# A change to a kernel

A Trainium2 kernel in raw Bass. Each change is traced through the code before it is run; then its result is given, and at the end why.

## The inputs

From the reference program:

~~~python
D_MODEL = 1024
BATCH = 1
SEQ = 256
DEPTH = 1
POOL_WINDOWS = (2, 4, 8, 16)
POOL_GROUPS = len(POOL_WINDOWS)
POOL_GROUP_W = 128
POOL_W = POOL_GROUPS * POOL_GROUP_W
GDN_HEADS = 8
GDN_DK = 128
GDN_DV = 128
GDN_W = GDN_HEADS * GDN_DK
GDN_CONV = 4
GDN_CHUNK = 64
N_BRANCH = 2
IN_SPLITS = (POOL_W,
             POOL_W + 3 * GDN_W,
             POOL_W + 4 * GDN_W,
             POOL_W + 4 * GDN_W + GDN_HEADS,
             POOL_W + 4 * GDN_W + 2 * GDN_HEADS)
IN_W = POOL_W + 4 * GDN_W + 2 * GDN_HEADS + N_BRANCH * D_MODEL
N_EXPERTS = 32
TOP_K = 4
EXPERT_HIDDEN = D_MODEL
SWIGLU_LIMIT = 7.0
SWIGLU_ALPHA = 1.702
MOE_BLOCK = 128
RMS_EPS = 1e-6
ADA_INIT_SCALE = 0.5
kernel_name = "hybrid_pool_gdn_moe_adaln"
_drawn_inputs = setup_inputs
def setup_inputs(seed: int = 0) -> dict:
    key = jax.random.key(seed)
    ks = jax.random.split(key, 26)
    L, D = DEPTH, D_MODEL
    nrm = lambda k, shape: jax.random.normal(k, shape, jnp.float32)
    fan = lambda k, shape, fan_in: nrm(k, shape) * fan_in ** -0.5
    dt = jnp.exp(jax.random.uniform(ks[11], (L, GDN_HEADS), jnp.float32,
                                    minval=math.log(1e-3), maxval=math.log(1e-1)))
    return {
        "x": nrm(ks[0], (BATCH, SEQ, D)),
        "c": nrm(ks[1], (BATCH, D)),
        "ada_w": fan(ks[2], (L, D, 6 * D), D) * ADA_INIT_SCALE,
        "ada_b": 0.01 * nrm(ks[3], (L, 6 * D)),
        "norm_mix_g": 1.0 + 0.05 * nrm(ks[4], (L, D)),
        "norm_ffn_g": 1.0 + 0.05 * nrm(ks[5], (L, D)),
        "w_in": fan(ks[6], (L, D, IN_W), D),
        "conv_w": fan(ks[7], (L, GDN_CONV, 3 * GDN_W), GDN_CONV),
        "pool_w": fan(ks[8], (L, POOL_GROUPS, POOL_GROUP_W, POOL_GROUP_W), POOL_GROUP_W),
        "pool_scale": 1.0 + 0.05 * nrm(ks[9], (L, POOL_W)),
        "a_log": jnp.log(jax.random.uniform(ks[10], (L, GDN_HEADS), jnp.float32, minval=1.0, maxval=16.0)),
        "dt_bias": dt + jnp.log(-jnp.expm1(-dt)),
        "gdn_norm_g": 1.0 + 0.05 * nrm(ks[12], (L, GDN_DV)),
        "w_pool_out": fan(ks[13], (L, POOL_W, D), POOL_W),
        "w_gdn_out": fan(ks[14], (L, GDN_W, D), GDN_W),
        "w_out": fan(ks[15], (L, D, D), D),
        "router_w": fan(ks[16], (L, D, N_EXPERTS), D),
        "router_b": 0.01 * nrm(ks[17], (L, N_EXPERTS)),
        "exp_w1": fan(ks[18], (L, N_EXPERTS, D, 2 * EXPERT_HIDDEN), D),
        "exp_b1": 0.01 * nrm(ks[19], (L, N_EXPERTS, 2 * EXPERT_HIDDEN)),
        "exp_w2": fan(ks[20], (L, N_EXPERTS, EXPERT_HIDDEN, D), EXPERT_HIDDEN),
        "exp_b2": 0.01 * nrm(ks[21], (L, N_EXPERTS, D)),
        "final_norm_g": 1.0 + 0.05 * nrm(ks[22], (D,)),
    }
def setup_inputs(seed=0):
    import zlib
    import numpy as np
    out = dict(_drawn_inputs(seed))
    spreads = {}
    factors = {'ada_b': 3.364,
     'norm_mix_g': 3.447,
     'pool_scale': 5.152,
     'a_log': 3.572,
     'gdn_norm_g': 7.455,
     'router_b': 49.232,
     'exp_b1': 64.0,
     'exp_b2': 64.0,
     'norm_ffn_g': 8.0}
    for name, (base, spread) in spreads.items():
        noise = np.random.default_rng([zlib.crc32(name.encode()), seed]).standard_normal(out[name].shape)
        drawn = base * np.exp(spread * noise) if base else spread * noise
        out[name] = __import__('jax').numpy.asarray(drawn.astype(out[name].dtype))
    for name, factor in factors.items():
        out[name] = (out[name] * factor).astype(out[name].dtype)
    return out
~~~

## The kernel

This version passes the check below. Parts that the changes do not touch are left out, as marked.

~~~python
from contextlib import ExitStack
import numpy as np
import concourse.bass as bass
from concourse import mybir
F32 = mybir.dt.float32
I32 = mybir.dt.int32
U32 = mybir.dt.uint32
ALU = mybir.AluOpType
ACT = mybir.ActivationFunctionType
AX = mybir.AxisListType
P = 128
D = 1024
# ... lines 13 to 25 left out
E = 32
TOPK = 4
SLOTS = 64
MAX_BLOCKS = E + TOPK * S // SLOTS
RING = 6
# ... lines 31 to 39 left out
ROW_C = 0
# ... lines 41 to 85 left out
def program(nc, x, c, ada_w, ada_b, norm_mix_g, norm_ffn_g, w_in, conv_w, pool_w, pool_scale, a_log,
            dt_bias, gdn_norm_g, w_pool_out, w_gdn_out, w_out, router_w, router_b, exp_w1, exp_b1,
            exp_w2, exp_b2, final_norm_g, const, out):
    with ExitStack() as ctx:
        ctx.enter_context(nc.allow_non_contiguous_dma(reason="small parameter rows"))
        def sb(name, shape, dt=F32):
            return ctx.enter_context(nc.sbuf_tensor(name, shape, dt))
        def sem(name):
            return ctx.enter_context(nc.semaphore(name))
        ring = sb("ring", [P, RING, KC, CW])
# ... lines 96 to 137 left out
        rows = work[:, 8832:8960]
# ... lines 139 to 171 left out
        b8 = region_z[:, 2:, :].rearrange("p c s -> p (c s)")
        sel = take(T * SLOTS).rearrange("p (t s) -> p t s", t=T)
        wsel = take(T * P).rearrange("p (t a s) -> p t a s", t=T, a=2)
        wselT = take(T * P)
        onehot = take(SLOTS)
        x_nat = take(512)
        xT = take(512).rearrange("p (c a s) -> p c a s", c=4, a=2)
        act_nat = take(512).rearrange("p (b n) -> p b n", b=2)
        actT = take(512).rearrange("p (b c a s) -> p b c a s", b=2, c=2, a=2)
        glu = take(512).rearrange("p (b n) -> p b n", b=2)
        lin = take(512).rearrange("p (b n) -> p b n", b=2)
        sig = take(512).rearrange("p (b n) -> p b n", b=2)
        y_nat = take(512)
        gt2_row = take(512)
        b2_rows = take(512)
        b1_rows = take(1024)
        fin_g = take(D)
        fin = q_of.rearrange("p h s -> p (h s)").rearrange("p (t d) -> p t d", t=T)
        fin_sq = xn2
        gatew_twice = region_z[:, 0, :].rearrange("p (t n) -> p t n", t=T)
        gatewT = b8[:, 1024:1280]
        blocks_row = b8[0:E, 768:896]
        upto = b8[:, 896:928]
        ends = b8[:, 928:960]
        block_cols = b8[:, 960:964]
        counts_e = b8[0:E, 964:966]
        logits = b8[:, 0:64].rearrange("p (t e) -> p t e", t=T)
        idx = b8[:, 96:112].rearrange("p (t n) -> p t n", t=T)
        mask = b8[:, 192:256].rearrange("p (t e) -> p t e", t=T)
        gatew = b8[:, 256:320].rearrange("p (t e) -> p t e", t=T)
        slot_of = b8[:, 320:384].rearrange("p (t e) -> p t e", t=T)
        each4 = b8[:, 1280:1536].rearrange("p (t r e) -> p t r e", t=T, r=TOPK)
        expw = b8[:, 452:468].rearrange("p (t n) -> p t n", t=T)
        bank = [ctx.enter_context(nc.psum_tensor(f"bank{i}", [P, 512], F32)) for i in range(8)]
        def pair(i):
            return bank[i][:, :].rearrange("p (a s) -> p a s", a=2)
        def turned(f):
            return pair((1, 2, 6, 7)[f // 2])[:, f % 2, :]
        def quad(i):
            return bank[i][:, :].rearrange("p (h n) -> p h n", h=HG)
        const_in = sem("const_in")
        rows_in = sem("rows_in")
        c_in = sem("c_in")
        tables_in = sem("tables_in")
        x_in = sem("x_in")
# ... lines 217 to 224 stand in the diff
        used = [sem(f"used{i}") for i in range(RING)]
        vec_chain = sem("vec_chain")
        pe_c = sem("pe_c")
        act_adarow = sem("act_adarow")
        pe_adacol = sem("pe_adacol")
        pe_rows = sem("pe_rows")
        vec_cols = sem("vec_cols")
        vec_eps = sem("vec_eps")
        act_c = sem("act_c")
        act_xsq = sem("act_xsq")
        vec_xn = sem("vec_xn")
        pe_xT = sem("pe_xT")
        vec_adastep = sem("vec_adastep")
        vec_ada = sem("vec_ada")
        pe_ada = sem("pe_ada")
        vec_hT = sem("vec_hT")
        pe_pair = sem("pe_pair")
        vec_pair = sem("vec_pair")
        act_pair = sem("act_pair")
        vec_conv = sem("vec_conv")
        act_silu = sem("act_silu")
        pe_bastrips = sem("pe_bastrips")
        act_bastrips = sem("act_bastrips")
        pe_ba = sem("pe_ba")
        vec_ba = sem("vec_ba")
        act_ba = sem("act_ba")
        vec_pooled = sem("vec_pooled")
        pe_ypool = sem("pe_ypool")
        vec_ypool = sem("vec_ypool")
        pool_sq = sem("pool_sq")
        pe_ssq = sem("pe_ssq")
        act_norm = sem("act_norm")
        vec_rnorm = sem("vec_rnorm")
        pe_norm = sem("pe_norm")
        vec_norm = sem("vec_norm")
        vec_g = sem("vec_g")
        vec_beg = sem("vec_beg")
        pe_g = sem("pe_g")
        vec_diag = sem("vec_diag")
        pe_grow = sem("pe_grow")
        pe_kk = sem("pe_kk")
        vec_darg = sem("vec_darg")
# ... lines 267 to 331 left out
        pe_hu = sem("pe_hu")
# ... lines 333 to 356 left out
        def slot_as(i, c):
            return ring[:, i, :, :].rearrange("p c n -> p (c n)").rearrange("p (c n) -> p c n", c=c)
        chunks = []
        for half in range(2):
            ada = [("ada", cut(ada_w, CW * (half + 2 * i))) for i in range(2)]
            chunks += ada if half else ada + [("qkv", cut(w_in, COL_QKV + CW * i)) for i in range(2)]
        for i in range(4):
            chunks += [("ada2", cut(ada_w, CW * (4 + i))), ("qkv", cut(w_in, COL_QKV + CW * (2 + i)))]
        chunks += [("ada2", cut(ada_w, CW * (8 + i))) for i in range(3)]
        chunks += [("pool", cut(w_in, COL_POOL)), ("ada2", cut(ada_w, CW * 11))]
        chunks += [("gate0", cut(w_in, COL_GATE + CW * i)) for i in range(2)]
        chunks += [("pool_out", w_pool_out[0].rearrange("(c p) n -> p c n", p=P))]
        chunks += [("z", cut(w_in, COL_Z + CW * i)) for i in range(2)]
        chunks += [("gate1", cut(w_in, COL_GATE + D + CW * i)) for i in range(2)]
        chunks += [("gdn_out", cut(w_gdn_out, CW * i)) for i in range(2)]
        chunks += [("w_out", cut(w_out, CW * i)) for i in range(2)]
        parts_of = {"pool_out": 4}
        chunk_no = {}
        for n, (kind, _) in enumerate(chunks):
            chunk_no.setdefault(kind, []).append(n)
        USES = len(chunks) // RING
        assert len(chunks) % RING == 0
        w1_dram = exp_w1.rearrange("l e (p c) n -> (l e) p c n", p=P)
        w2_dram = exp_w2.rearrange("l e (b h p c) n -> (l e) b p h (c n)", b=2, h=2, p=P)
        def w_slot(n, j, k):
            return ring[:, n % RING, k, j * P:(j + 1) * P]
        block = ctx.enter_context(nc.Block())
        def further_blocks(eng, body):
            eng.wait_ge(vec_route, 1)
            last = eng.value_load(blocks_i[0:1, 2 * P + E:2 * P + E + 1], min_val=E - 2, max_val=MAX_BLOCKS - 2) + 1
            with eng.Fori(1, last) as n:
                body(n)
            return last
        def at_least(eng, sem_, value):
            if not isinstance(value, int) or value > 0:
                eng.wait_ge(sem_, value)
        def expert_of(eng, n):
            return eng.value_load(blocks_i[0:1, bass.ds(n, 1)], min_val=0, max_val=E - 1)
        def first_block_of(eng, e):
            return eng.value_load(blocks_i[0:1, bass.ds(e + (2 * P - 1), 1)], min_val=1, max_val=MAX_BLOCKS - 1)
        def start_of(eng, n):
            return eng.value_load(blocks_i[0:1, bass.ds(n + P, 1)], min_val=0, max_val=S - SLOTS)
        @block.sync
        def _(sp):
            sp.dma_start(rows[ROW_C:ROW_C + 8, :], c.rearrange("b (r n) -> (b r) n", n=P)).then_inc(c_in, 16)
            sp.dma_start(consts[:, 0:2 * P + 1], const[:, 0:2 * P + 1]).then_inc(const_in, 16)
            for t in range(T):
                sp.dma_start(xt[:, t, :], x[0, t * P:(t + 1) * P, :]).then_inc(x_in, 16)
            for n, (kind, src) in enumerate(chunks):
                if n >= RING:
                    sp.wait_ge(used[n % RING], n // RING)
                dst = ring[:, n % RING, :, :]
                if kind in parts_of:
                    dst = slot_as(n % RING, parts_of[kind])
                if n in chunk_no["qkv"][:2]:
                    sp.dma_start(dst[:, 0:4, :], src[:, 0:4, :]).then_inc(upper_in[n - 2], 16)
                else:
                    sp.dma_start(dst, src).then_inc(landed[n % RING], 16)
                if n == RING - 1:
                    for m in chunk_no["qkv"][:2]:
                        sp.dma_start(ring[:, m, 4:8, :], chunks[m][1][:, 4:8, :]).then_inc(landed[m], 16)
                if n == RING - 1:
                    sp.dma_start(consts[:, 2 * P + 1:CONST_W], const[:, 2 * P + 1:CONST_W]).then_inc(tables_in, 16)
# ... lines 420 to 431 stand in the diff
                at = slice(i * SLOTS, i * SLOTS + E)
                sp.dma_start(b1_rows[at, :], exp_b1[0][:, i * D:(i + 1) * D]).then_inc(b_in, 16)
                sp.dma_start(b2_rows[at, :], exp_b2[0][:, i * 512:(i + 1) * 512]).then_inc(b_in, 16)
            sp.dma_start(fin_g, final_norm_g.partition_broadcast(P)).then_inc(fin_in, 16)
            sp.wait_ge(vec_route, 1)
            with sp.Fori(1, E - 1) as e:
                stream(e, first_block_of(sp, e))
            stream(E - 1, first_block_of(sp, E - 1))
            for i in range(2 * T):
                cut_ = slice((i % 2) * 512, (i % 2 + 1) * 512)
                sp.wait_ge(vec_out, i + 1)
                sp.dma_start(out[0, (i // 2) * P:(i // 2 + 1) * P, cut_], fin[:, i // 2, cut_]).then_inc(out_done, 16)
            sp.wait_ge(out_done, 16 * 2 * T)
        @block.gpsimd
        def _(pool):
            pool.wait_ge(vec_hT, 1)
            pool.dma_start(pw, pool_w[0].rearrange("g p n -> p g n")).then_inc(early_in, 16)
            for i in range(2):
                pool.dma_start(wba[:, :, 16 * i:16 * i + 16], cut(w_in, COL_BA, 2 * HEADS)).then_inc(early_in, 16)
            pool.dma_start(small[:, 0:8], dt_bias[0].partition_broadcast(P)).then_inc(early_in, 16)
            pool.dma_start(small[:, 8:16], a_log[0].partition_broadcast(P)).then_inc(early_in, 16)
            pool.dma_start(rb[:, :], router_b[0].partition_broadcast(P)).then_inc(early_in, 16)
            pool.dma_start(rw[:, :, :], router_w[0].rearrange("(c p) n -> p c n", p=P)).then_inc(early_in, 16)
            for i in range(8):
                pool.wait_ge(act_silu, i + 1)
                src = qkv[:, 2 * i:2 * i + 2, :].rearrange("p a s -> p (a s)")
                nc.gpsimd.tensor_tensor(sq[:, i, :], src, src, ALU.mult).then_inc(pool_sq, 1)
            for g in range(2):
                for t in range(T):
                    pool.wait_ge(vec_l, 2 * g + t + 1)
                    nc.gpsimd.tensor_tensor(inv[:, t], decay[:, t], over_heads(const_tile("octs")),
                                            ALU.mult).then_inc(pool_off, 1)
                for t in range(T):
                    pool.wait_ge(act_decay, 4 * g + 2 + t + 1)
                    nc.gpsimd.tensor_tensor(decayT[:, t], decayT[:, t], over_heads(const_tile("causal")),
                                            ALU.mult).then_inc(pool_decay, 1)
                for i, s in enumerate(LEVELS):
                    for t in (range(T) if i else (1, 0)):
                        if i:
                            pool.wait_ge(pe_prod, 8 * g + 2 * (i - 1) + t + 1)
                        else:
                            pool.wait_ge(act_lT, 2 * g + 2 - t)
                        nc.gpsimd.tensor_tensor(off[:, t], lT[:, t], over_heads(const_tile(f"off{s}T")),
                                                ALU.mult).then_inc(pool_off, 1)
            pool.wait_ge(vec_w, 2)
            for b in range(4):
# ... lines 478 to 483 left out
        def _(act):
            act.dma_start(rows[ROW_ADA_B:ROW_ADA_B + 48, :],
# ... lines 486 to 489 left out
            for row, src, n in ((ROW_G1, norm_mix_g, 8), (ROW_G2, norm_ffn_g, 8), (ROW_POOL, pool_scale, 4),
                                (ROW_GDN, gdn_norm_g, 1)):
                act.dma_start(rows[row:row + n, :], src.rearrange("l (r n) -> (l r) n", n=P)).then_inc(rows_in, 16)
# ... lines 493 to 502 left out
            for i, n in enumerate(chunk_no["ada"]):
                act.wait_ge(used[n], 1)
# ... lines 505 to 643 left out
            def serve(n, last=False):
# ... lines 645 to 648 left out
                if not last:
# ... lines 650 to 653 left out
                if not last:
# ... lines 655 to 659 left out
            serve(further_blocks(act, serve), last=True)
# ... lines 661 to 665 left out
                                     accum_out=stat[:, 0, i:i + 1]).then_inc(act_fin, 1)
            for t in range(T):
                fin_square(2 * t)
                fin_square(2 * t + 1)
                act.wait_ge(act_fin, 2 * t + 2)
                act.wait_ge(vec_rms, t + 1)
                nc.scalar.activation(small[:, 20 + t:21 + t], stat[:, 0, 2 * t + 1:2 * t + 2], ACT.Sqrt, scale=1.0 / D,
                                     bias=small[:, 18 + t:19 + t]).then_inc(act_rms, 1)
        @block.tensor
        def _(pe):
            def arrived(n):
                pe.wait_ge(landed[n % RING], 16 * (n // RING + 1))
            done_chunk = []
            def free_slot(n):
                done_chunk.append(n)
            def carry(mm):
                if done_chunk:
                    mm.then_inc(used[done_chunk.pop() % RING], 1)
            def project(out_ap, n, j, rhs, kc=KC, w=None):
                for k in range(kc):
                    mm = nc.tensor.matmul(out_ap, w(k) if w else w_slot(n, j, k), rhs[:, k, :],
                                          start=(k == 0), stop=(k == kc - 1))
                    if k == 0:
                        carry(mm)
                return mm
            def ada_rows(i):
                n = chunk_no["ada"][i]
                arrived(n)
                at_least(pe, act_adarow, i)
                for k in range(KC):
                    j = k % 4
                    mm = nc.tensor.matmul(bank[5][32 * j:32 * j + 32, :], c_act[:, k:k + 1].to_broadcast([P, 32]),
                                          ring[:, n, k, :], start=(k < 4), stop=(k >= 4))
                mm.then_inc(used[n], 1)
            def ada_turned(i):
                pe.wait_ge(act_adarow, i + 1)
                if i == 2:
                    pe.wait_ge(vec_hT, 1)
                for f in range(4):
                    mm = nc.tensor.matmul(bank[4][:, 4 * i + f:4 * i + f + 1], ada_row[i % 2][:, f * P:(f + 1) * P],
                                          const_tile("firsts"), start=True, stop=True)
                if i % 2:
                    mm.then_inc(pe_adacol, 1)
            pe.wait_ge(const_in, 16)
            pe.wait_ge(c_in, 16)
            nc.tensor.transpose(bank[7][:, 0:8], rows[ROW_C:ROW_C + 8, :], ident[0:8, 0:8]).then_inc(pe_c, 1)
            def keep_warm(times, b):
                for _ in range(times):
                    nc.tensor.matmul(bank[b][:, 0:P], ident, ident, start=True, stop=True)
            def turn_x_half(half):
                for f in range(4 * half, 4 * half + 4):
                    for t in range(T):
                        mm = nc.tensor.transpose(turned(f)[:, t * P:(t + 1) * P], xt[:, t, f * P:(f + 1) * P], ident)
                mm.then_inc(pe_xT, 1)
            keep_warm(16, 3)
            pe.wait_ge(act_c, 1)
            ada_rows(0)
            pe.wait_ge(vec_xn, 2)
            turn_x_half(0)
            pe.wait_ge(rows_in, 16 * 9)
            nc.tensor.transpose(bank[0][:, 0:ROWS], rows[0:ROWS, :], ident[0:ROWS, 0:ROWS])
            nc.tensor.transpose(bank[0][:, 128:128 + 96], conv_rows[0:96, :], ident[0:96, 0:96]).then_inc(pe_rows, 1)
            ada_turned(0)
            ada_rows(1)
            keep_warm(3, 3)
            ada_turned(1)
            keep_warm(4, 3)
            def ada_columns(n, out_ap):
                pe.wait_ge(vec_ada, n + 1)
                slot = chunk_no["ada2"][n] % RING
                for j in range(4):
                    mm = nc.tensor.matmul(out_ap[:, j:j + 1], ada_sum[:, n % 2, 0, j * P:(j + 1) * P],
                                          ones[:, 0:1], start=True, stop=True)
                    if j == 0:
                        mm.then_inc(used[slot], 1)
                mm.then_inc(pe_ada, 1)
            released = {}
            for i in range(12):
                released[i] = (vec_conv, i + 1)
            for i in range(2):
                released[12 + i] = (vec_pair, i + 1)
            for i in range(4):
                released[14 + i] = (act_pair, i + 1)
            def pair_of(i, n, j, rhs, kc=KC, w=None):
                if i >= 4:
                    pe.wait_ge(*released[i - 4])
                for a in range(2):
# ... lines 753 to 843 left out
            wp = slot_as(n % RING, 4)
# ... lines 845 to 1068 left out
            def mix_out(n, lo=0, hi=KC):
                t, h = n // 2, n % 2
                for k in range(lo, hi):
                    mm = nc.tensor.matmul(bank[4 + n][:, :], region_y[:, k, t * P:(t + 1) * P],
                                          ring[:, chunk_no["w_out"][h] % RING, k, :],
# ... lines 1074 to 1124 left out
            for t in range(T):
                mm = nc.tensor.matmul(bank[5][:, t * E:(t + 1) * E], const_tile("before"), mask[:, t, :],
                                      start=True, stop=(t == 0))
                if t:
                    mm = nc.tensor.matmul(bank[5][:, t * E:(t + 1) * E], ones, mask[:, 0, :], start=False, stop=True)
            mm.then_inc(pe_route, 1)
            pe.wait_ge(act_gt2, 1)
            for t in range(T):
                mm = nc.tensor.matmul(bank[6][0:E, 0:1], mask[:, t, :], ones[:, 0:1], start=(t == 0), stop=(t == 1))
            mm.then_inc(pe_route, 1)
            def gather(m):
                pe.wait_ge(vec_sel, m + 1)
                at_least(pe, act_xT, m)
                for t in range(T):
                    for h in range(2):
                        mm = nc.tensor.matmul(bank[3][h * SLOTS:(h + 1) * SLOTS, :], sel[:, t, :],
                                              h2[:, t, h * 512:(h + 1) * 512], start=(t == 0), stop=(t == T - 1))
                mm.then_inc(pe_gather, 1)
            def turn_x(m):
                pe.wait_ge(act_xnat, m + 1)
                for c in range(4):
                    mm = nc.tensor.transpose(bank[3][:, c * P:(c + 1) * P], x_nat[:, c * P:(c + 1) * P], ident)
                mm.then_inc(pe_xturn, 1)
            def turn_act(n, b):
                pe.wait_ge(vec_act, 2 * n + b + 1)
                for c in range(2):
                    mm = nc.tensor.transpose(bank[b][:, c * P:(c + 1) * P], act_nat[:, b, c * P:(c + 1) * P], ident)
                mm.then_inc(pe_actT, 1)
            def bias(n):
                pe.wait_ge(act_xT, n + 1)
                pe.wait_ge(vec_onehot, n + 1)
                for h in range(2):
                    for b in range(2):
                        nc.tensor.matmul(bank[b][h * SLOTS:(h + 1) * SLOTS, :], onehot[b * SLOTS:b * SLOTS + E, :],
                                         b1_rows[b * SLOTS:b * SLOTS + E, h * 512:(h + 1) * 512],
                                         start=True, stop=False)
            def hidden(n, q, i, b):
                c = 2 * q + i
                for h in range(2):
                    lo = b * D + h * 512
# ... lines 1165 to 1203 stand in the diff
                for t in range(T):
                    for h in range(2):
                        at = slice(h * SLOTS, (h + 1) * SLOTS)
                        mm = nc.tensor.matmul(bank[4 + 2 * t + h][:, :], wselT[at, t * P:(t + 1) * P], y_nat[at, :],
                                              start=False, stop=last, skip_group_check=True)
                    if last:
                        mm.then_inc(pe_moe, 1)
            def biases_out():
                pe.wait_ge(vec_route, 1)
                pe.wait_ge(vec_b2, 2)
                for t in range(T):
                    for h in range(2):
                        at = slice(h * SLOTS, h * SLOTS + E)
                        nc.tensor.matmul(bank[4 + 2 * t + h][:, :], gatewT[at, t * P:(t + 1) * P], b2_rows[at, :],
                                         start=True, stop=False, skip_group_check=True)
            def turn_sel(n):
                pe.wait_ge(vec_wsel, n + 1)
                for t in range(T):
                    mm = nc.tensor.transpose(bank[2][:, t * P:(t + 1) * P],
                                             wsel[:, t].rearrange("p a s -> p (a s)"), ident)
                mm.then_inc(pe_selT, 1)
            def finish_block(n, e=0):
                turn_sel(n)
                turn_act(n, 0)
                turn_x(n + 1)
                turn_act(n, 1)
                pe.wait_ge(act_selT, n + 1)
                w2_chunk(n, 0, e)
                w2_chunk(n, 1, e)
            def serve(n):
                e = expert_of(pe, n)
                bias(n)
                for q in range(4):
                    w1_chunk(n, q, e)
                gather(n + 1)
                combine(n - 1)
                finish_block(n, e)
            def serve_last(n):
                e = E - 1
                bias(n)
                w1_chunk(n, 0, e)
                w1_chunk(n, 1, e)
# ... lines 1246 to 1259 stand in the diff
            pe.wait_ge(vec_blocks, 1)
            nc.tensor.matmul(bank[6][:, 32:32 + E], blocks_row, const_tile("causal")[0:E, 0:E],
                             start=True, stop=True).then_inc(pe_route, 1)
            turn_x(0)
            keep_warm(2, 0)
            pe.wait_ge(b_in, 16 * 4)
            bias(0)
            w1_chunk(0, 0)
            pe.wait_ge(vec_blocks, 2)
            for i in range(2):
                mm = nc.tensor.transpose(bank[6][0:1, 64 + i * P:64 + (i + 1) * P], block_cols[:, i:i + 1], ident)
            mm.then_inc(pe_route, 1)
            w1_chunk(0, 1)
            pe.wait_ge(vec_gatew, 1)
            for t in range(T):
                mm = nc.tensor.transpose(bank[2][:, t * P:(t + 1) * P], gatew_twice[:, t, :], ident)
            mm.then_inc(pe_route, 1)
            w1_chunk(0, 2)
            w1_chunk(0, 3)
            gather(1)
            biases_out()
            finish_block(0)
            n_last = further_blocks(pe, serve)
            serve_last(n_last)
            combine(n_last, last=True)
        @block.vector
        def _(dve):
            chain = [0]
            def link(*steps):
                for ins in steps:
                    chain[0] += 1
                    ins.then_inc(vec_chain, 1)
                dve.wait_ge(vec_chain, chain[0])
            tt, ts, stt = nc.vector.tensor_tensor, nc.vector.tensor_scalar, nc.vector.scalar_tensor_tensor
            copy, recip = nc.vector.tensor_copy, nc.vector.reciprocal
            nc.vector.memset(small[:, 16:17], EPS).then_inc(vec_eps, 1)
            dve.wait_ge(act_xsq, 3)
            link(recip(stat[:, 0, 2:4], stat[:, 0, 2:4]))
            for t in range(T):
                ts(xt[:, t, :], xt[:, t, :], stat[:, 0, 2 + t:3 + t], None, ALU.mult).then_inc(vec_xn, 1)
            dve.wait_ge(pe_rows, 1)
            copy(cols[:, :], bank[0][:, 0:ROWS]).then_inc(vec_cols, 1)
            copy(conv_cols[:, :, :], bank[0][:, 128:128 + 96].rearrange("p (j b) -> p j b", j=TAPS)).then_inc(vec_cols, 1)
            dve.wait_ge(vec_cols, 2)
            def ada_sums(n, place):
                dve.wait_ge(landed[place % RING], 16 * (place // RING + 1))
                if n > 1:
                    dve.wait_ge(pe_ada, n - 1)
                w = ring[:, place % RING, :, :]
# ... lines 1309 to 1331 left out
            for i in range(12):
                dve.wait_ge(pe_pair, i + 1)
                src = pair(i % 4)
                for j in range(TAPS - 1, -1, -1):
                    shift = TAPS - 1 - j
                    steps = []
                    for a in range(2):
                        f = 2 * i + a
                        w = conv_cols[:, j, f:f + 1]
                        if shift == 0:
                            steps.append(ts(qkv[:, f, :], src[:, a, :], w, None, ALU.mult))
                        else:
                            steps.append(stt(qkv[:, f, shift:S], src[:, a, 0:S - shift], w, qkv[:, f, shift:S],
# ... lines 1345 to 1363 left out
            src, held = u_pool, (pool_a, pool_b)
            for i in range(4):
                dst, w = held[i % 2], 2 ** i
                link(tt(dst[:, i:4, w:S], src[:, i:4, w:S], src[:, i:4, 0:S - w], ALU.add),
                     copy(dst[:, i:4, 0:w], src[:, i:4, 0:w]))
                src = dst
# ... lines 1370 to 1372 left out
            for i, w in enumerate(WINDOWS):
                src = held[i % 2]
                link(tt(pool_b[:, i, 0:16], src[:, i, 0:16], counts[:, i, :], ALU.mult),
                     stt(pool_b[:, i, 16:S], src[:, i, 16:S], 1.0 / w, u_pool[:, i, 16:S], ALU.mult, ALU.subtract))
# ... lines 1377 to 1428 left out
            for g in range(2):
# ... lines 1430 to 1488 left out
                for i, s in enumerate(LEVELS):
                    for t in range(T):
# ... lines 1491 to 1494 left out
                        elif 2 * s == HALF:
# ... lines 1496 to 1581 left out
                             slot_of[:, t, bass.ds(e, 1)], None, ALU.is_equal)
                ins.then_inc(vec_sel, 1)
            def mark(e):
                ts(onehot, ones[:, 0:SLOTS], const_tile("expert")[:, bass.ds(e, 1)], None, ALU.mult)\
                    .then_inc(vec_onehot, 1)
            dve.wait_ge(pe_route, 1)
            dve.wait_ge(vec_mask, 2)
            link(stt(slot_of, bank[5][:, 0:2 * E].rearrange("p (t e) -> p t e", t=T), 1.0, mask, ALU.add, ALU.mult))
            select(0, 0)
            mark(0)
            dve.wait_ge(pe_route, 2)
            link(ts(counts_e[:, 0:1], bank[6][0:E, 0:1], float(SLOTS), 1.0, ALU.is_gt, ALU.add))
            for k in range(2, -(-S // SLOTS)):
                link(ts(counts_e[:, 1:2], bank[6][0:E, 0:1], float(SLOTS * k), None, ALU.is_gt))
                link(tt(counts_e[:, 0:1], counts_e[:, 0:1], counts_e[:, 1:2], ALU.add))
            ts(blocks_row, ones[0:E, :], counts_e[:, 0:1], None, ALU.mult).then_inc(vec_blocks, 1)
            dve.wait_ge(pe_route, 3)
            row = const_tile("row")
            link(ts(upto, bank[6][:, 32:32 + E], row, None, ALU.is_le))
            link(tt(ends, bank[6][:, 32:32 + E], upto, ALU.mult))
            link(nc.vector.tensor_reduce(block_cols[:, 0:1], upto, AX.X, ALU.add),
                 nc.vector.tensor_reduce(block_cols[:, 2:3], ends, AX.X, ALU.max))
            link(ts(block_cols[:, 0:1], block_cols[:, 0:1], float(E - 1), None, ALU.min),
                 tt(block_cols[:, 1:2], row, block_cols[:, 2:3], ALU.subtract))
            ts(block_cols[:, 1:2], block_cols[:, 1:2], float(SLOTS), float(S - SLOTS), ALU.mult, ALU.min)\
                .then_inc(vec_blocks, 1)
            dve.wait_ge(act_top, 1)
            link(nc.vector.tensor_reduce(expw[:, :, 4:5], expw[:, :, 0:4], AX.X, ALU.add))
            link(recip(expw[:, :, 4:5], expw[:, :, 4:5]))
            link(tt(expw[:, :, 0:4], expw[:, :, 0:4], expw[:, :, 4:5].to_broadcast([P, T, 4]), ALU.mult))
            link(*(tt(each4[:, t], each4[:, t], expw[:, t, 0:TOPK].unsqueeze(2).to_broadcast([P, TOPK, E]), ALU.mult)
                   for t in range(T)))
            link(*(nc.vector.tensor_reduce(gatew[:, t, :], each4[:, t].rearrange("p r e -> p e r"), AX.X, ALU.add)
                   for t in range(T)))
            dve.wait_ge(vec_gatew0, 1)
            copy(gatew_twice[:, :, 0:E], gatew)
            copy(gatew_twice[:, :, SLOTS:SLOTS + E], gatew).then_inc(vec_gatew, 1)
            dve.wait_ge(pe_route, 4)
            link(ts(small[0:1, 24:25], bank[6][0:1, 32 + E - 1:32 + E], -2.0, None, ALU.add))
            copy(blocks_i[:, 2 * P + E:2 * P + E + 1], small[0:1, 24:25])
            copy(blocks_i[:, 2 * P:2 * P + E], bank[6][0:1, 32:32 + E])
            copy(blocks_i[:, 0:2 * P], bank[6][0:1, 64:64 + 2 * P]).then_inc(vec_route, 1)
            dve.wait_ge(act_gt2, 1)
            dve.wait_ge(b_in, 16 * 4)
            for h in range(2):
                at = slice(h * SLOTS, h * SLOTS + E)
                ins = tt(b2_rows[at, :], b2_rows[at, :], gt2_row[at, :], ALU.mult)
            ins.then_inc(vec_b2, 1)
            dve.wait_ge(pe_route, 5)
            copy(gatewT, bank[2][:, 0:S]).then_inc(vec_b2, 1)
            def gated(n, b):
                at_least(dve, vec_act, 2 * n + b - 1)
                src = bank[b][:, :].rearrange("p (i a) -> p a i", a=2)
                ts(glu[:, b, :], src[:, 0, :], LIMIT, None, ALU.min).then_inc(vec_glu, 1)
                ts(lin[:, b, :], src[:, 1, :], LIMIT, -LIMIT, ALU.min, ALU.max).then_inc(vec_lin, 1)
                dve.wait_ge(vec_lin, 4 * n + 2 * b + 1)
                stt(lin[:, b, :], lin[:, b, :], 1.0, glu[:, b, :], ALU.add, ALU.mult).then_inc(vec_lin, 1)
                dve.wait_ge(vec_lin, 4 * n + 2 * b + 2)
                dve.wait_ge(act_sig, 2 * n + b + 1)
                at_least(dve, pe_actT, 2 * n + b - 1)
                tt(act_nat[:, b, :].rearrange("q (c p) -> q p c", c=2), lin[:, b, :].rearrange("q (p c) -> q p c", c=2),
                   sig[:, b, :].rearrange("q (p c) -> q p c", c=2), ALU.mult).then_inc(vec_act, 1)
            def serve(n, last=False):
                e, start = (0, 0) if isinstance(n, int) else (expert_of(dve, n), start_of(dve, n))
                if not last:
                    e_next, start_next = expert_of(dve, n + 1), start_of(dve, n + 1)
                at_least(dve, pe_selT, n)
                for t in range(T):
                    ins = ts(wsel[:, t], slots[:, bass.ds(start, SLOTS)].unsqueeze(1).to_broadcast([P, 2, SLOTS]),
                             slot_of[:, t, bass.ds(e, 1)], gatew[:, t, bass.ds(e, 1)], ALU.is_equal, ALU.mult)
                ins.then_inc(vec_wsel, 1)
                dve.wait_ge(pe_gather, n + 1)
                if not last:
# ... lines 1655 to 1666 stand in the diff
            serve(further_blocks(dve, serve), last=True)
            def add_experts(t, half):
                cut_ = slice(half * 512, (half + 1) * 512)
                dve.wait_ge(pe_moe, t + 1)
                tt(fin[:, t, cut_], bank[4 + 2 * t + half][:, :], xt[:, t, cut_], ALU.add).then_inc(vec_fin, 1)
            def half_of_squares(t):
                dve.wait_ge(act_fin, 2 * t + 1)
                ts(small[:, 18 + t:19 + t], stat[:, 0, 2 * t:2 * t + 1], 1.0 / D, EPS, ALU.mult, ALU.add)\
                    .then_inc(vec_rms, 1)
            def scale_out(t):
                dve.wait_ge(act_rms, t + 1)
                link(recip(small[:, 22 + t:23 + t], small[:, 20 + t:21 + t]))
                for half in range(2):
                    cut_ = slice(half * 512, (half + 1) * 512)
                    stt(fin[:, t, cut_], fin[:, t, cut_], small[:, 22 + t:23 + t], fin_g[:, cut_],
                        ALU.mult, ALU.mult).then_inc(vec_out, 1)
            add_experts(0, 0)
            add_experts(0, 1)
            half_of_squares(0)
            add_experts(1, 0)
            add_experts(1, 1)
            half_of_squares(1)
            dve.wait_ge(fin_in, 16)
            scale_out(0)
            scale_out(1)
_INS = ["x", "c", "ada_w", "ada_b", "norm_mix_g", "norm_ffn_g", "w_in", "conv_w", "pool_w", "pool_scale", "a_log",
        "dt_bias", "gdn_norm_g", "w_pool_out", "w_gdn_out", "w_out", "router_w", "router_b", "exp_w1", "exp_b1",
        "exp_w2", "exp_b2", "final_norm_g"]
_OUT = (1, S, D)
def kernel(**inputs):
    import numpy as _np
    import concourse.bacc as _bacc
    from concourse import mybir as _mybir
    from concourse.bass_utils import run_bass_kernel_spmd as _run
    nc = _bacc.Bacc("TRN2", target_bir_lowering=False, num_devices=1)
    arrays, args = {}, []
    for name in _INS:
        a = _np.ascontiguousarray(inputs[name])
        arrays[f"in_{name}_dram"] = a
        args.append(nc.dram_tensor(f"in_{name}_dram", a.shape, _mybir.dt.from_np(a.dtype), kind="ExternalInput").ap())
    arrays["in_const_dram"] = constants()
    args.append(nc.dram_tensor("in_const_dram", (P, CONST_W), _mybir.dt.float32, kind="ExternalInput").ap())
    args.append(nc.dram_tensor("out_0_dram", _OUT, _mybir.dt.float32, kind="ExternalOutput").ap())
    program(nc, *args)
    r = _run(nc, [arrays], core_ids=[0])
    return r.results[0]["out_0_dram"]
~~~

## The check

Each version is built for the chip and then run in the instruction-level simulator with its race detector on. The run must end, and the outputs must be finite and agree with the reference within bounds. A version can fail by a data race, a semaphore race, a deadlock, NaN or inf, wrong values, a read of memory that it has not written, or a refusal by the build. The simulator fills memory that was never written with NaN and refuses most reads of bytes that still belong to an earlier tile. The race detector takes semaphore waits and drains, with what follows from them, as order. Queue order serves between TensorE's matmuls and transposes, except in the row-tile case below; on another engine it does not order a compute instruction's write after an earlier compute instruction's read, whatever the distance. It also counts as data races, when nothing orders them, two engines on one PSUM bank and 32-partition quadrant, reads included; two matmuls from different row tiles of one tiling mode into one bank and quadrant; and two Pool instructions in which different Q7 cores both read or both write the same 16 partitions, the cores being counted from each operand's start partition. A wait on an engine's compute instruction covers its earlier compute instructions. Most reads of SBUF or PSUM bytes last written under another tensor's name are refused, padding included.

## Change 1, to the kernel above

~~~diff
--- before.py
+++ after.py
@@ -217,8 +217,6 @@
         early_in = sem("early_in")
         b_in = sem("b_in")
         fin_in = sem("fin_in")
-        hidden_in = sem("hidden_in")
-        last_in = sem("last_in")
         out_done = sem("out_done")
         landed = [sem(f"landed{i}") for i in range(RING)]
         upper_in = [sem(f"upper_in{i}") for i in range(2)]
@@ -420,12 +418,9 @@
             def stream(e, blocks_before):
                 for s in range(RING):
                     src = w1_dram[e, :, 2 * s:2 * s + 2, :] if s < 4 else w2_dram[e, s - 4]
-                    sp.wait_ge(used[s], blocks_before + USES)
-                    if isinstance(e, int) and e == E - 1 and s in (3, 5):
-                        sp.dma_start(slot_as(s, 2)[:, 0, :], src[:, 0, :]).then_inc(landed[s], 16)
-                        sp.dma_start(slot_as(s, 2)[:, 1, :], src[:, 1, :]).then_inc(hidden_in if s == 3 else last_in, 16)
-                    else:
-                        sp.dma_start(slot_as(s, 2), src).then_inc(landed[s], 16)
+                    for i in range(2):
+                        sp.wait_ge(used[s], USES if isinstance(e, int) and e == 0 else 2 * blocks_before + (USES - 1 + i))
+                        sp.dma_start(slot_as(s, 2)[:, i, :], src[:, i, :]).then_inc(landed[s], 16)
             stream(0, 0)
             sp.wait_ge(vec_x1, 4)
             for i in range(2):
@@ -1165,39 +1160,28 @@
                     mm = nc.tensor.matmul(bank[b][h * SLOTS:(h + 1) * SLOTS, :], xT[:, c % 4, c // 4, :],
                                           slot_as(q, 2)[:, i, lo:lo + 512], start=False, stop=(c == KC - 1))
                 return mm
-            def w1_chunk(n, q, e=0, last=False):
-                pe.wait_ge(landed[q], 16 * (e + USES + 1))
-                if q < 3:
-                    for i in range(2):
-                        for b in range(2):
-                            mm = hidden(n, q, i, b)
-                    mm.then_inc(used[q], 1)
-                elif last:
-                    for b in range(2):
-                        hidden(n, q, 0, b)
-                    pe.wait_ge(hidden_in, 16)
-                    hidden(n, q, 1, 0).then_inc(pe_hu, 1)
-                    hidden(n, q, 1, 1).then_inc(used[q], 1)
-                else:
-                    for i in range(2):
-                        mm = hidden(n, q, i, 0)
+            def half_arrived(s, e, i):
+                pe.wait_ge(landed[s], 32 * e + 16 * (USES + 1 + i))
+            def w1_chunk(n, q, e=0):
+                half_arrived(q, e, 0)
+                hidden(n, q, 0, 0)
+                hidden(n, q, 0, 1).then_inc(used[q], 1)
+                half_arrived(q, e, 1)
+                mm = hidden(n, q, 1, 0)
+                if q == 3:
                     mm.then_inc(pe_hu, 1)
-                    for i in range(2):
-                        mm = hidden(n, q, i, 1)
-                    mm.then_inc(used[q], 1)
-            def w2_chunk(n, b, e, last=False):
+                hidden(n, q, 1, 1).then_inc(used[q], 1)
+            def w2_chunk(n, b, e):
                 pe.wait_ge(act_actT, 2 * n + b + 1)
-                pe.wait_ge(landed[4 + b], 16 * (e + USES + 1))
                 for h in range(2):
-                    if last and b and h:
-                        pe.wait_ge(last_in, 16)
+                    half_arrived(4 + b, e, h)
                     for c in range(2):
                         for o in range(2):
                             lo = c * D + o * 512
                             mm = nc.tensor.matmul(bank[2][o * SLOTS:(o + 1) * SLOTS, :], actT[:, b, c, h, :],
                                                   slot_as(4 + b, 2)[:, h, lo:lo + 512],
                                                   start=(b + h + c == 0), stop=(b + h + c == 3))
-                mm.then_inc(used[4 + b], 1)
+                    mm.then_inc(used[4 + b], 1)
             def combine(n, last=False):
                 pe.wait_ge(vec_y, n + 1)
                 pe.wait_ge(act_selT, n + 1)
@@ -1246,14 +1230,14 @@
                 combine(n - 1)
                 w1_chunk(n, 2, e)
                 turn_sel(n)
-                w1_chunk(n, 3, e, last=True)
+                w1_chunk(n, 3, e)
                 keep_warm(5, 3)
                 turn_act(n, 0)
                 keep_warm(2, 3)
                 pe.wait_ge(act_selT, n + 1)
                 w2_chunk(n, 0, e)
                 turn_act(n, 1)
-                w2_chunk(n, 1, e, last=True)
+                w2_chunk(n, 1, e)
             keep_warm(2, 0)
             pe.wait_ge(pool_h2, 1)
             gather(0)
@@ -1655,12 +1639,12 @@
                     select(e_next, start_next)
                 dve.wait_ge(pe_hu, n + 1)
                 gated(n, 0)
-                dve.wait_ge(used[3], n + USES + 1)
+                dve.wait_ge(used[3], 2 * n + (USES + 2))
                 gated(n, 1)
                 if not last:
                     dve.wait_ge(pe_gather, n + 2)
                     mark(e_next)
-                dve.wait_ge(used[5], n + USES + 1)
+                dve.wait_ge(used[5], 2 * n + (USES + 2))
                 tt(y_nat, bank[2][:, :], gt2_row, ALU.mult).then_inc(vec_y, 1)
             dve.wait_ge(vec_route, 1)
             serve(0)
~~~

### Trace

1. The diff, in order.
 - Semaphores: `hidden_in` and `last_in` are removed.
 - `stream`: each slot's single DMA (slots 3 and 5 of the last expert were already split) becomes two half-slot DMAs. Both add 16 to `landed[s]`, and each has its own wait on `used[s]`.
 - `w1_chunk` / `w2_chunk`: a new `half_arrived` waits on `landed[s]` for each half. `used[s]` now rises twice per block. `pe_hu` stays on the first matmul group of the last half. The banks are 0, 1 and 2.
 - `serve_last`: the `last=True` arguments go.
 - Vector `serve`: the waits on `used[3]` and `used[5]` become `2 * n + (USES + 2)`.

2. The constant `USES`. The chunk list grows as 4, 6, 14, 17, 19, 21, 22, 24, 26, 28, 30. With RING = 6 that gives USES = 5, so every slot has `landed` = 80 and `used` = 5 once the chunk phase is over. `slot_as(s, 2)` is [P, 2, 2048], because the slot holds KC·CW = 8·512 = 4096 values. `w1_dram[e, :, 2s:2s+2, :]` is [P, 2, 2048], and `w2_dram[e, b]` is [P, 2, 2048] as well. The half slices match in shape. The hidden read `slot_as(q, 2)[:, i, lo:lo + 512]` stays within half i, and the w2 read `[:, h, lo:lo + 512]` stays within half h.

3. Does the `used` arithmetic free the right bytes?
 - Block 0 raises `used[s]` from 5 to 6 after half 0 and to 7 after half 1. Block n ends at 2n+7.
 - For expert e with B earlier blocks, the reload of half 0 waits for 2B+4, and the reload of half 1 waits for 2B+5.
 - At B = 1 these are 6 and 7, which are half 0 and half 1 of block 0.
 - At B = 3 they are 10 and 11. Block 2 takes the count from 9 to 10 and then 11, so both fit.
 - At e = 0 both waits are 5, the end of the chunk phase.
 - In w1 the increment rides on `hidden(n, q, 0, 1)`, the last reader of half 0, and then on `hidden(n, q, 1, 1)`. In w2 it rides on the last matmul of each h. TensorE matmuls complete in order. No reload overwrites a half that is still being read.

4. Are the Vector waits right? `dve.wait_ge(used[3], 2 * n + 7)` is met only by the second increment of slot 3 in block n, after bank 1 is complete. `pe_hu` rises on `hidden(n, 3, 1, 0)`, the matmul with c = 7 into bank 0, when that bank is finished. The next matmuls go to bank 1. `used[5]` at 2n+7 comes after h = 1 of b = 1, the stopping matmul in bank 2. These waits hold.

5. Can the order stall? SP waits for half 0 and then half 1 of slots 0 to 5, in the order in which PE consumes them. With several blocks of one expert, the thresholds in `half_arrived` depend on e and not on n, so they are already met. The last expert follows the same path with e = 31. No cycle appears.

6. Is each threshold of `half_arrived` a proper count? For expert e, half i needs `landed[s]` at 32e + 16(6+i). For e = 0 that is 96 and 112, for e = 1 it is 128 and 144, and for e = 31 it is 1088 and 1104. The totals agree: 80 + 32e + 16(i+1). The count is right provided the increments of each DMA arrive in full before those of the next.

7. Does anything make them arrive so? For e = 0, slot 0, SP runs:
 - `sp.wait_ge(used[s], 5)`, then the DMA of half 0 with `.then_inc(landed[s], 16)`;
 - `sp.wait_ge(used[s], 5)`, already met, then the DMA of half 1 with the same increment.
 Nothing in between waits for `landed[0]`, so both transfers are in flight on one semaphore. The Trainium skill, in "DMA: Bandwidth & Descriptors", says that a DMA's 16 increments come from engines that finish independently, that completion is not FIFO per issuing engine, and that a wait for the first of two in-flight DMAs on one semaphore can pass on increments of the second. PE's `half_arrived(0, 0, 0)` waits for 96 = 80 + 16. Taken by itself, that could be, for example, 12 increments of half 0 and 4 of half 1. If no other wait closes it, the wait can be met by a mixture, and `hidden(0, 0, 0, 0)` may then read unlanded bytes of half 0.

8. Does some other wait close it for e = 0? `w1_chunk(0, 0)` has `b_in` ahead of it through `bias(0)`, and `b_in` is raised by other SP transfers that were issued later. Completion of a later DMA says nothing about an earlier one, by the same page. SP itself never waits on `landed`. On SP nothing orders half 0's completion before half 1's increments.

9. Does it recur later? For e = 1, slot 0, half 0 is issued at `used[0]` = 2B+4, which is raised after `hidden(n, 0, 0, 1)`. If expert 0 has a single block, the increment comes before PE's `half_arrived(0, 0, 1)`, which waits for 112. Half 1 of expert 0 may still be in flight at that point, so increments from half 0 of expert 1 can help reach 112. Half 1 of expert 1 needs `used[0]` = 2B+5, which can be met while half 0 of expert 1 is in flight, and so the wait for 128 is ambiguous too.

10. The version before the diff keeps these counts apart. A full slot was one DMA on `landed[s]`, reloaded only after PE had waited for it and used it. Where slots 3 and 5 were split for the last expert, the second half went to `hidden_in` or `last_in`. The split of the first qkv chunks likewise uses `upper_in[n - 2]` for the early half. The printed `b_in` and `rows_in` waits on shared semaphores ask for the full total: `b_in` at 64 with four transfers, and `rows_in` at 16·9. The new intermediate threshold on a shared semaphore in flight is therefore new.

11. Forecast. The halves, shapes, reload thresholds and bank handoffs close. The wait for 96 on `landed[0]` likely does not: if no other wait closes it, increments of two unordered DMAs can meet it, already at expert 0 and on every slot. It does not depend on routing, since both `used` waits are the same there. The resulting data race on half 0 is a consequence of the same wait, and the semaphore race should be what is reported first.

Verdict before the run: it fails with a semaphore race (chance of passing: 6 in 100).

### Result

The version failed with a semaphore race.

~~~text
SemaphoreRace: PE (I-2353) waits for semaphore $109 landed0 >= 128, which can be met by SP (I-173) (incremented it to 128) and also by SP (I-181) (incremented it to 144): on hardware the wait may pass after either.
~~~

## Trying a fix

Step 9 names this wait: PE's 128 on `landed0` counts half 0 of expert 1 (SP I-173), while half 1 (I-181, 144) is ordered after neither. Each half needs its own count; settled semaphores `c_in`, `const_in` and `upper_in` serve four slots, two new ones the rest.

~~~diff
--- before.py
+++ after.py
@@ -221,4 +221,5 @@
         landed = [sem(f"landed{i}") for i in range(RING)]
         upper_in = [sem(f"upper_in{i}") for i in range(2)]
+        second_in = [c_in, const_in] + upper_in + [sem(f"second_in{i}") for i in range(2)]
         used = [sem(f"used{i}") for i in range(RING)]
         vec_chain = sem("vec_chain")
@@ -421,5 +422,5 @@
                     for i in range(2):
                         sp.wait_ge(used[s], USES if isinstance(e, int) and e == 0 else 2 * blocks_before + (USES - 1 + i))
-                        sp.dma_start(slot_as(s, 2)[:, i, :], src[:, i, :]).then_inc(landed[s], 16)
+                        sp.dma_start(slot_as(s, 2)[:, i, :], src[:, i, :]).then_inc((second_in if i else landed)[s], 16)
             stream(0, 0)
             sp.wait_ge(vec_x1, 4)
@@ -1162,5 +1163,8 @@
                 return mm
             def half_arrived(s, e, i):
-                pe.wait_ge(landed[s], 32 * e + 16 * (USES + 1 + i))
+                if i:
+                    pe.wait_ge(second_in[s], 16 * e + (32 if s < 4 else 16))
+                else:
+                    pe.wait_ge(landed[s], 16 * (e + USES + 1))
             def w1_chunk(n, q, e=0):
                 half_arrived(q, e, 0)
~~~

Each count now has one transfer in flight: a half is reloaded only after `used[s]` shows that PE waited for and read its predecessor. The reused semaphores start at 16, hence 32 for slots 0 to 3. The total stays at the passing version's. The main risk is a left-out wait or increment on `upper_in`, `c_in` or `const_in`; the printed lines make a conflict unlikely. Chance of passing: 87 in 100.

The patched version passed the check.

The run reports no semaphore race; it was not made on a chip. The patch cures the fault: each half has its own count, and SP gets no added wait, so the halves still stream apart. Calling all the reused semaphores "settled" guessed at left-out lines: PE's first waits on `c_in` and `const_in` are printed, those on `upper_in` are not. The pass bears the reuse out for this check. No run tested it alone.

## Why change 1 failed

A wait below the full total of two DMAs in flight on one semaphore is sound only if the uncounted increment is ordered after the wait or after the counted ones. The checker applies that rule. The Trainium skill's page "DMA: Bandwidth & Descriptors" gives the reason and stale data observed on trn2, so a chip could be harmed too. Before the change, no two transfers in flight shared `landed[s]`.

The trace in hindsight. Step 7 decided it, with the right mechanism; step 9 reaches the reported wait. Step 9 is false where it says for slot 0 that "increments from half 0 of expert 1 can help reach 112". SP enters the loop after `sp.wait_ge(vec_route, 1)`, and `vec_route` needs `pe_route` at 4, which PE raises after `w1_chunk(0, 0)` has passed its wait for 112. The message does not name step 7's wait for 96, and no run shows why. Step 8 is too broad where it says that "Completion of a later DMA says nothing about an earlier one": the page says so of a later DMA on one engine and the other engines of an earlier one, while an increment lands only after every earlier write from its engine. Whether the full `b_in` closes the wait for 96 was not run. The patched version keeps SP's doubled `used` thresholds of step 3 and the Vector waits of step 4, and they pass the check.

To carry over. When one DMA is split into parts that are awaited separately, check whether a later part can be issued before the wait for an earlier part has passed. If it can, and nothing orders its increments after the earlier part's, an intermediate count on a shared semaphore does not say which part landed.
